# A change to a kernel

A Trainium2 kernel in raw Bass. Each change is traced through the code before it is run; then its result is given, and at the end why.

## The inputs

From the reference program:

~~~python
D_MODEL = 1024
BATCH = 1
SEQ = 256
DEPTH = 1
CHUNK = 64
EPS = 1e-6
A_HEADS = 8
A_DK = 128
A_DV = 128
A_QK = A_HEADS * A_DK
A_V = A_HEADS * A_DV
CONV_W = 4
CONV_CH = 2 * A_QK + A_V
B_HEADS = 8
B_DK = 128
B_DV = 128
B_K = B_HEADS * B_DK
B_V = B_HEADS * B_DV
IN_SPLITS = (A_QK, A_QK, A_V, A_HEADS, A_HEADS, A_V, B_K, B_V, B_K, B_V, D_MODEL, D_MODEL)
IN_WIDTH = 3 * A_QK + 2 * A_V + 2 * A_HEADS + 2 * B_K + 2 * B_V + 2 * D_MODEL
N_KEYS = 128
N_EXPERTS = N_KEYS * N_KEYS
P_HEADS = 8
P_DKEY = 256
P_DHALF = P_DKEY // 2
P_TOPK = 16
P_TOKEN_BLOCK = 128
DEPTH_2 = 2
N_MIXERS = 2
N_POOL_LAYERS = (DEPTH_2 + 1) // 2
N_ATTN_LAYERS = DEPTH_2 // 2
ALPHA = (2.0 * DEPTH_2) ** 0.25
BETA = (8.0 * DEPTH_2) ** -0.25
LN_EPS = 1e-5
POOL_WINDOWS = (2, 4, 8, 16)
N_GROUPS = len(POOL_WINDOWS)
GROUP_W = D_MODEL // N_GROUPS
HEAD_DIM = 64
N_HEADS = D_MODEL // (2 * HEAD_DIM)
V_DIM = 2 * HEAD_DIM
D_ATTN = N_HEADS * V_DIM
Q_BLOCK = 128
NUM_BUCKETS = 32
def setup_inputs(seed=0):
    out = dict(first_inputs(seed))
    for name, value in second_inputs(seed + 1).items():
        if name != "x":
            out[name + "_2"] = value
    return out
def setup_inputs(seed=0):
    import zlib
    import numpy as np
    out = dict(_drawn_inputs(seed))
    spreads = {}
    factors = {'a_onorm': 3.794,
     'b_lower_bound': 4.545,
     'b_onorm': 3.921,
     'final_norm': 2.739,
     'pool_scale_2': 8.0,
     'subln_g_2': 8.0}
    for name, (base, spread) in spreads.items():
        noise = np.random.default_rng([zlib.crc32(name.encode()), seed]).standard_normal(out[name].shape)
        drawn = base * np.exp(spread * noise) if base else spread * noise
        out[name] = jnp.asarray(drawn.astype(out[name].dtype))
    for name, factor in factors.items():
        out[name] = (out[name] * factor).astype(out[name].dtype)
    return out
~~~

## The kernel

This version passes the check below. Parts that the changes do not touch are left out, as marked.

~~~python
from contextlib import ExitStack
import numpy as np
import concourse.bass as bass
from concourse import mybir
F32 = mybir.dt.float32
I32 = mybir.dt.int32
U32 = mybir.dt.uint32
ALU = mybir.AluOpType
ACT = mybir.ActivationFunctionType
AX_X = mybir.AxisListType.X
P = 128
D = 1024
# ... lines 13 to 21 left out
TOPK = 16
P_HEADS = 8
SLOTS = P_HEADS * TOPK
# ... lines 25 to 39 left out
WEIGHTS = [("conv", 6), ("a_gate", 2), ("b_f", 2), ("b_i", 2), ("b_q", 2), ("b_gate", 2), ("g_a", 2),
           ("g_b", 2), ("branch_a", 2), ("branch_b", 2), ("w_out", 2), ("w_pq", 4),
           ("ff0", FF_PANELS), ("down0", DOWN_PANELS), ("qk", 4), ("v", 2), ("w_o", 2),
           ("ff1", FF_PANELS), ("down1", DOWN_PANELS)]
BY_TILE = ("branch_a", "branch_b", "w_out", "w_pq")
_at = [x for x, _ in WEIGHTS].index(BY_TILE[0])
_one = WEIGHTS[_at:_at + len(BY_TILE)]
PLAN = (WEIGHTS[:_at] + [(f"{x}.{m}", n) for m in range(TILES) for x, n in _one]
# ... lines 48 to 54 left out
FIRST, N_PANELS = first_of(PLAN)
IN_WALL, WALL_PANELS = first_of(WEIGHTS)
COUNT = dict(PLAN)
WALL_AT = [IN_WALL[x.split(".")[0]] + q for x, n in PLAN for q in range(n)]
HALF_AT = {}
for _name, _n in PLAN:
    HALF_AT[_name] = sum(n for x, n in PLAN if FIRST[x] < FIRST[_name]
# ... lines 62 to 105 left out
        self.sem = ctx.enter_context(nc.semaphore(name))
# ... lines 107 to 111 left out
        self.sem = ctx.enter_context(nc.semaphore(name))
# ... lines 113 to 140 left out
class Core:
    def __init__(self, nc, ctx, dram):
        self.nc, self.dram = nc, dram
        self.sb = lambda name, shape, dt=F32: ctx.enter_context(nc.sbuf_tensor(name, shape, dt))
        self.panels = self.sb("panels", [P, 2, PANEL])
# ... lines 146 to 156 left out
        self.panel_done = sig("panel_done")
# ... lines 158 to 219 left out
    def part(self, m, n):
        return self.area(PARTS * D * m + D * n, HEADS, P)
    def row(self, m, n):
        return self.area(PARTS * D * m + D * n, D)
    def stream(self, sp, name, less=0):
        first, n = FIRST[name] + 2, min(COUNT[name], N_PANELS - FIRST[name] - 2) - less
        wall = self.dram["wall"]
        at = WALL_AT[first:first + max(n, 0)]
        if n // 2 > 1 and at == list(range(at[0], at[0] + n)):
            pair = wall[at[0]:at[0] + n // 2 * 2].rearrange("(g s) p n -> g s p n", s=2)
            with sp.Fori(0, n // 2) as i:
                for par in range(2):
                    slot = (first + par) % 2
                    sp.wait_ge(self.panel_done.sem, 2 * i + (first + par - 1))
# ... lines 234 to 238 left out
        for q in range(loaded, n):
            slot = (first + q) % 2
            sp.wait_ge(self.panel_done.sem, first + q - 1)
            sp.dma_start(self.panels[:, slot, :], wall[at[q]]).then_inc(self.panel_loaded[slot].sem, 16)
    def restart(self, sp, name):
        for q in range(2):
            at = FIRST[name] + q
            sp.dma_start(self.panels[:, at % 2, :], self.dram["wall"][WALL_AT[at]])\
              .then_inc(self.panel_loaded[at % 2].sem, 16)
    def wait_panel(self, pe, name, i, par):
        first = FIRST[name]
# ... lines 250 to 252 left out
    def products(self, pe, name, actT, channel_major):
        first = FIRST[name]
        base = list(self.bank_uses)
        def body(i, par):
            slot = self.wait_panel(pe, name, i, par)
            w = self.panels[:, slot, :].rearrange("p (k n) -> p k n", k=KC)
            for j in range(2):
# ... lines 260 to 271 left out
                mm.then_inc((self.half_done if j == 0 else self.panel_done).sem, 1)
        pairs(pe, COUNT[name], body)
        self._used(name)
    def _used(self, name):
        first = FIRST[name]
        for q in range(COUNT[name]):
            for j in range(2):
                self.bank_uses[2 * ((first + q) % 2) + j] += 1
    def product_beside(self, pe, n):
# ... lines 281 to 296 left out
        mm.then_inc((self.half_done if j == 0 else self.panel_done).sem, 1)
    def read_beside(self, act, n):
        name, q, j = BESIDE[n]
        bank = 2 * ((FIRST[name] + q) % 2) + j
        done = self.half_done if j == 0 else self.panel_done
        act.wait_ge(done.sem, (HALF_AT[name] if j == 0 else FIRST[name]) + q + 1)
# ... lines 303 to 311 left out
    def product_of_tile(self, pe, name, q, actT, channel_major):
# ... lines 313 to 326 left out
        mm.then_inc(self.panel_done.sem, 1)
    def products_of_tile(self, pe, name, actT, channel_major):
        for q in range(COUNT[name]):
            self.product_of_tile(pe, name, q, actT, channel_major)
    def evacuate(self, eng, name, read, halves=(0, 1)):
        first = FIRST[name]
        def body(i, par):
            slot = (first + par) % 2
            for j in halves:
                done = self.half_done if j == 0 else self.panel_done
# ... lines 337 to 339 left out
        pairs(eng, COUNT[name], body)
# ... lines 341 to 496 left out
def project(c):
# ... lines 498 to 502 left out
    with nc.Block() as block:
# ... lines 504 to 512 left out
            sp.dma_start(c.area(LOW_0, D), c.dram["rows"][ROW["b_low0"]]).then_inc(c.loaded.sem, 16)
            sp.dma_start(c.area(LOW_1, D), c.dram["rows"][ROW["b_low1"]]).then_inc(c.loaded.sem, 16)
# ... lines 515 to 542 left out
        def _(dve):
            dve.memset(raw[:, :, 0:3], 0.0).then_inc(c.next("zeros"), 1)
            def conv(i, par):
                slot = (FIRST["conv"] + par) % 2
# ... lines 547 to 560 left out
                                                               op0=ALU.mult, op1=ALU.add)
                            ins.then_inc(c.dve_chain.next(), 1)
            with dve.Fori(0, COUNT["conv"] // 2) as i:
                c.dve_chain.begin(i, 4 * 2 * CONV_W)
                for par in range(2):
                    conv(i, par)
            c.dve_chain.end(COUNT["conv"] // 2)
            dve.wait_ge(*c.dve_chain.made())
            dve.memset(c.small[:, 700:701], 0.0).then_inc(c.next("conv"), 1)
            dve.wait_ge(*c.loaded.count(128))
    c.loaded.base += 128
    c.end_stage()
class Units:
    def __init__(self, c, names):
        self.c, self.names = c, list(names)
        self.at = {x: i for i, x in enumerate(self.names)}
        assert len(self.at) == len(self.names)
        self.n = 0
    def bank(self, name):
        return 4 + 2 * (self.at[name] % 2)
    def view(self, name, groups=HEADS):
        b = self.bank(name)
        return self.c.ps[:, b:b + 2, :].rearrange("p b (g n) -> p (b g) n", g=groups // 2)
    def emptied(self, name):
        assert self.names[self.n] == name, (name, self.names[self.n])
        u = self.at[name]
        return self.c.pair_read[u % 2].count(u // 2)
    def filled(self):
        u, self.n = self.n, self.n + 1
        return self.c.pair_full[u % 2].sem
    def full(self, name):
        u = self.at[name]
        return self.c.pair_full[u % 2].count(u // 2 + 1)
    def freed(self, name):
        return self.c.pair_read[self.at[name] % 2].sem
    def read_out(self, name):
        u = self.at[name]
        return self.c.pair_read[u % 2].count(u // 2 + 1)
    def close(self):
        n = len(self.names)
        assert self.n == n, (self.n, n)
        for p in range(2):
            self.c.pair_full[p].base += (n + 1 - p) // 2
            self.c.pair_read[p].base += (n + 1 - p) // 2
def norm_gate_act(c, act, o, stat, squared, turn_no):
    act.activation(squared, o, ACT.Square).then_inc(c.next("o_squares"), 1)
    act.wait_ge(*c.count("o_mean", turn_no))
    act.activation(stat[:, 16:24], stat[:, 8:16], ACT.Sqrt).then_inc(c.next("o_root"), 1)
def norm_gate_dve(c, dve, o, gate, which, stat, squared, turn_no, eps=EPS, done=None):
    def step(ins):
        ins.then_inc(c.dve_chain.next(), 1)
        dve.wait_ge(*c.dve_chain.made())
    dve.wait_ge(*c.count("o_squares", turn_no))
    step(dve.tensor_reduce(stat[:, 0:8], squared, AX_X, ALU.add))
    dve.tensor_scalar(stat[:, 8:16], stat[:, 0:8], 1.0 / DH, eps, ALU.mult, ALU.add).then_inc(c.next("o_mean"), 1)
    step(dve.tensor_tensor(o, o, spread(c.onorm[:, which, :], HEADS), ALU.mult))
    dve.wait_ge(*c.count("o_root", turn_no))
    step(dve.reciprocal(stat[:, 24:32], stat[:, 16:24]))
    step(dve.tensor_tensor(o, o, along(stat[:, 24:32], DH), ALU.mult))
    if gate is not None:
        dve.tensor_tensor(gate, gate, o, ALU.mult).then_inc(c.next(done), 1)
def gated_norm_scalar(c, act, of, m, o, stat, squared):
    act.activation(squared, o, ACT.Square).then_inc(c.up(f"{of}_squares"), 1)
    act.wait_ge(*c.at(f"{of}_mean", m))
    act.activation(stat[:, 16:24], stat[:, 8:16], ACT.Sqrt).then_inc(c.up(f"{of}_root"), 1)
def gated_norm_vector(c, dve, of, m, o, gate, which, stat, squared):
    def step(ins):
        ins.then_inc(c.dve_chain.next(), 1)
        dve.wait_ge(*c.dve_chain.made())
    dve.wait_ge(*c.at(f"{of}_squares", m))
    step(dve.tensor_reduce(stat[:, 0:8], squared, AX_X, ALU.add))
    dve.tensor_scalar(stat[:, 8:16], stat[:, 0:8], 1.0 / DH, EPS, ALU.mult, ALU.add)\
       .then_inc(c.up(f"{of}_mean"), 1)
    step(dve.tensor_tensor(o, o, spread(c.onorm[:, which, :], HEADS), ALU.mult))
    step(dve.tensor_tensor(gate, gate, o, ALU.mult))
    dve.wait_ge(*c.at(f"{of}_root", m))
    step(dve.reciprocal(stat[:, 24:32], stat[:, 16:24]))
    dve.tensor_tensor(gate, gate, along(stat[:, 24:32], DH), ALU.mult).then_inc(c.up(f"{of}_done"), 1)
GROUP = 2
ADD_EVERY = 4
DIAG_RING = 8
BEHIND = 3
UV = 2 * D
# ... lines 644 to 650 stand in the diff
        nc = c.nc
        self.c = c
        self.diags = [c.row(0, DIAGS)[:, P * n:P * (n + 1)] for n in range(DIAG_RING)]
        self.experts, self.gates, self.dots_at, self.weights = (
            c.area(KEPT + 256 * n, TILES, SLOTS) for n in range(4))
        sem = lambda name: ctx.enter_context(nc.semaphore(name))
        self.dotted, self.added, self.summed = sem("row_dotted"), sem("row_added"), sem("row_summed")
        self.gelu_made, self.weight_made, self.diag_made = sem("gelu_made"), sem("weight_made"), sem("diag_made")
        flat = c.panels.rearrange("p s n -> p (s n)")
        in_panels = [flat[:, UV * n:UV * (n + 1)] for n in range(4)]
        in_tile0 = [c.area(UV * n, UV) for n in range(4)]
        in_tile1 = [c.area(PARTS * D + D + UV * n, UV) for n in range(3)]
        in_scratch = [c.area(SCRATCH + UV * n, UV) for n in range(6)]
        self.bufs = in_panels + in_tile0 + in_tile1 + in_scratch
        self.row_in = [sem(f"row_in{n}") for n in range(len(self.bufs))]
        self.panel_bufs, end = range(4), 2 * SLOTS
        self.spans = {n: [(0, PANELS_UNTIL), (SLOTS, end)] for n in self.panel_bufs}
        self.spans.update({n: [(CHOICE_FREE, end)] for n in range(4, 7)})
        self.spans.update({7: [(0, end)], 8: [(DELTA_FREE, end)], 9: [(PARTS_FROM, end)], 10: [(PARTS_FROM, end)]})
        self.spans.update({n: [(SLOTS + CHOICE_FREE, end)] for n in range(11, 14)})
        self.spans.update({14: [(DELTA_FREE, end)], 15: [(DELTA_FREE, end)], 16: [(0, end)]})
        self.place()
        self.at_engine = {"pool": 0, "dve": 0, "act": 0, "pe": 0}
    def place(self):
        last = {n: n - len(self.bufs) for n in range(len(self.bufs))}
        turns = [0] * len(self.bufs)
        self.buf_of, self.before, self.turn = [], [], []
        for r in range(2 * SLOTS):
            if r == PANELS_UNTIL:
                self.panel_slots = [last[n] for n in self.panel_bufs]
            free = [n for n in last if any(a <= r < b for a, b in self.spans[n])]
            n = min(free, key=last.get)
            self.buf_of.append(n)
            self.before.append(last[n])
            last[n] = r
            turns[n] += 1
            self.turn.append(turns[n])
    def of_pe(self, r):
        return r - -(-r // ADD_EVERY)
    def wait_used(self, eng, r):
        if r % ADD_EVERY == 0:
            eng.wait_ge(self.added, r // ADD_EVERY + 1)
        else:
            eng.wait_ge(self.summed, self.of_pe(r) + 1)
    def gpsimd(self, pool):
        for r in range(2 * SLOTS):
            m, q = divmod(r, SLOTS)
            if q % QUARTER == 0:
                pool.wait_ge(*self.c.at("experts_named", m, q // QUARTER + 1))
            if q == CHOICE_FREE:
                pool.wait_ge(*self.c.at("experts_named", m, 4))
            if r == SLOTS:
                pool.wait_ge(self.c.panel_done.sem, FIRST["w_pq.1"] + COUNT["w_pq.1"])
            if r == DELTA_FREE:
                pool.wait_ge(*self.c.at("delta_done", 1))
            if r == PARTS_FROM:
                pool.wait_ge(*self.c.at("hgrn_done", 1))
            if self.before[r] >= 0:
                self.wait_used(pool, self.before[r])
            pool.indirect_dma_start(
                out=self.bufs[self.buf_of[r]], out_offset=None, in_=self.c.dram["expert_uv"],
                in_offset=bass.IndirectOffsetOnAxis(ap=self.experts[:, m, q:q + 1].bitcast(U32), axis=0),
            ).then_inc(self.row_in[self.buf_of[r]], 16)
    def vector(self, dve):
        for r in range(2 * SLOTS + BEHIND):
            if r < 2 * SLOTS:
                self.dot(dve, r)
            if r >= BEHIND and (r - BEHIND) % ADD_EVERY == 0:
                self.add(dve, r - BEHIND)
            yield r + 1
    def dot(self, dve, r):
        m, q = divmod(r, SLOTS)
        u = self.bufs[self.buf_of[r]][:, 0:D]
        dve.wait_ge(self.row_in[self.buf_of[r]], 16 * self.turn[r])
        dve.scalar_tensor_tensor(out=u, in0=u, scalar=1.0, in1=self.c.row(m, H2), op0=ALU.mult, op1=ALU.mult,
                                 accum_out=self.dots_at[:, m, q:q + 1]).then_inc(self.dotted, 1)
    def add(self, dve, r):
        m, q = divmod(r, SLOTS)
        v = self.bufs[self.buf_of[r]][:, D:UV].rearrange("p (a b) -> p a b", b=P)
        y = self.y(m)
        dve.wait_ge(self.weight_made, r + 1)
        if q == 0:
            dve.wait_ge(self.c.panel_done.sem, FIRST[f"w_pq.{m}"] + COUNT[f"w_pq.{m}"])
            ins = dve.tensor_scalar(y, v, self.weights[:, m, q:q + 1], None, ALU.mult)
        else:
            dve.wait_ge(self.added, r // ADD_EVERY)
            ins = dve.scalar_tensor_tensor(out=y, in0=v, scalar=self.weights[:, m, q:q + 1], in1=y,
                                           op0=ALU.mult, op1=ALU.add)
        ins.then_inc(self.added, 1)
    def y(self, m):
        return self.c.xT[:, :, m * P:(m + 1) * P]
    def scalar(self, act):
        for r in range(2 * SLOTS + BEHIND):
            if r % GROUP == GROUP - 1 and r < 2 * SLOTS:
                m, q = divmod(r + 1 - GROUP, SLOTS)
                if q % QUARTER == 0:
                    act.wait_ge(*self.c.at("gates_made", m, q // QUARTER + 1))
                self.weigh(act, r + 1 - GROUP)
            yield r + 1
    def weigh(self, act, first):
        m, q = divmod(first, SLOTS)
        act.wait_ge(self.dotted, first + GROUP)
        hidden = self.dots_at[:, m, q:q + GROUP]
        act.activation(hidden, hidden, ACT.Gelu).then_inc(self.gelu_made, 1)
        act.wait_ge(self.gelu_made, first // GROUP + 1)
        for k in range(GROUP):
            act.activation(self.weights[:, m, q + k:q + k + 1], self.gates[:, m, q + k:q + k + 1], ACT.Copy,
                           scale=self.dots_at[:, m, q + k:q + k + 1]).then_inc(self.weight_made, 1)
        for k in range(GROUP):
            r = first + k
            if r % ADD_EVERY == 0:
                continue
            act.wait_ge(self.weight_made, r + 1)
            if self.of_pe(r) >= DIAG_RING:
                act.wait_ge(self.summed, self.of_pe(r) + 1 - DIAG_RING)
            act.activation(self.diags[self.of_pe(r) % DIAG_RING], self.c.mat("ident"), ACT.Copy,
                           scale=self.weights[:, m, q + k:q + k + 1]).then_inc(self.diag_made, 1)
    def tensor(self, pe):
        for r in range(2 * SLOTS + BEHIND):
            if r >= BEHIND and (r - BEHIND) % ADD_EVERY:
                self.sum(pe, r - BEHIND)
            yield r + 1
    def sum(self, pe, r):
        m, q = divmod(r, SLOTS)
        v = self.bufs[self.buf_of[r]][:, D:UV]
        banks = [1 - m, 3 - m]
        if q == 1:
            for b in banks:
                pe.wait_ge(self.c.bank_read[b].sem, self.c.bank_uses[b])
        pe.wait_ge(self.diag_made, self.of_pe(r) + 1)
        for half, b in enumerate(banks):
            mm = pe.matmul(self.c.ps[:, b, :], self.diags[self.of_pe(r) % DIAG_RING],
                           v[:, half * HALF:(half + 1) * HALF], start=(q == 1), stop=(q == SLOTS - 1))
        mm.then_inc(self.summed, 1)
def finish_vector(c, dve):
    rows = c.experts
    for m in range(TILES):
        end = (m + 1) * SLOTS
# ... lines 789 to 806 left out
CHOOSE_UNITS = {f"scores{j}": [f"scores{j}"] for j in range(4)}
# ... lines 808 to 819 left out
        self.S = slot(STATE_A)
# ... lines 821 to 986 left out
    ones, ident, after = c.mat("ones"), c.mat("ident"), c.mat("after")
# ... lines 988 to 1089 left out
        self.S = slot(STATE_B)
# ... lines 1091 to 1101 left out
    act.activation(t.k_t, t.f, ACT.Copy, scale=-1.0, bias=1.0).then_inc(c.up("k_b"), 1)
# ... lines 1103 to 1227 left out
        pe.wait_ge(*un.emptied(name(f"o.{ch}")))
        for h in range(HEADS):
            out = un.view(name(f"o.{ch}"))[:, h, :]
            pe.matmul(out, t.q_dec[:, h, :], t.S[:, h, :], start=True, stop=False)
            mm = pe.matmul(out, t.a_qk[r, h, :], t.v[r, h, :], start=False, stop=True)
        mm.then_inc(un.filled(), 1)
        heads(f"s.{ch}", lambda h: t.k_dec[r, h, :], lambda h: t.v[r, h, :])
        yield f"os{ch}"
        pe.wait_ge(*un.read_out(name(f"s.{ch}")))
    yield "gate"
class Tile:
    def __init__(self, c, m):
        base = SCRATCH if m else 0
        slot = lambda n, *shape: c.area(base + D * n, *shape)
        self.o_a, self.o_b, self.g_a, self.g_b = (c.row(m, a) for a in (GATE_A, GATE_B, MIX_A, MIX_B))
        self.aT, self.bT, self.mixT = (slot(n, KC, P) for n in (1, 2, 3))
        self.norm_row, self.squared = slot(4, D), slot(5, D)
        self.h2, self.x = c.row(m, H2), c.x[:, m, :]
        self.h2T = c.xT[:, :, m * P:(m + 1) * P]
        self.stat = c.small[:, 400 + 4 * m:404 + 4 * m]
        at = lambda n, *shape: c.area(base + 512 * n, *shape)
        self.qT = [at(n, 4, P) for n in (0, 1)]
        self.scores = [at(n, 4, N_KEYS) for n in (2, 3)]
        self.keys = slot(2, 2 * P_HEADS, N_KEYS)
        self.left, self.cand = at(8, 4, N_KEYS), at(9, 2, TOPK * TOPK)
        self.cand_left, self.hot = at(10, 2, TOPK * TOPK), at(8, 2, TOPK, TOPK)
        tops = base + 512 * 11
        self.top, self.best = c.area(tops, 4, TOPK), c.area(tops + 128, 2, TOPK)
        self.top_at, self.best_at = c.area(tops + 64, 4, TOPK), c.area(tops + 160, 2, TOPK)
        self.half_at = [c.area(tops + 192 + 32 * n, 2, TOPK) for n in range(2)]
        self.named = [c.area(tops + 256 + 32 * n, 2, TOPK) for n in range(2)]
        self.top_key = c.area(tops + 320, 4, TOPK)
        self.iota, self.total = c.small[:, IOTA:IOTA + TOPK], c.small[:, 408 + 8 * m:416 + 8 * m]
        self.experts = c.area(KEPT, TILES, SLOTS)[:, m]
        self.gates = c.area(KEPT + 256, TILES, P_HEADS, TOPK)[:, m]
        self.first = FIRST[f"branch_a.{m}"]
        self.names = [f"{x}.{m}" for x in ("branch_a", "branch_b", "w_out")]
        self.pq = f"w_pq.{m}"
        self.un = lambda name: f"choose{m}.{name}"
def tile_tensor(c, m, pe):
    t, un = Tile(c, m), c.un
    pe.wait_ge(*c.at("delta_done", m))
    turn_tile(c, pe, t.o_a)
    yield "turn_a"
    pe.wait_ge(*c.at("hgrn_done", m))
    turn_tile(c, pe, t.o_b)
    turned_b = [(b, c.bank_uses[b]) for b in (0, 2)]
    yield "turn_b"
    c.products_of_tile(pe, t.names[0], t.aT, channel_major=False)
    yield "a"
    for b, n in turned_b:
        pe.wait_ge(c.bank_read[b].sem, n)
    c.products_of_tile(pe, t.names[1], t.bT, channel_major=False)
    c.uses_at[f"mix.{m}"] = list(c.bank_uses)
    yield "b"
    pe.wait_ge(*c.at("mix", m))
    turn_tile(c, pe, t.g_a)
    yield "mix"
    wait_turned_tile_read(c, pe)
    c.products_of_tile(pe, t.names[2], t.mixT, channel_major=False)
    c.uses_at[f"out.{m}"] = list(c.bank_uses)
    yield "out"
    pe.wait_ge(*c.at("h2", m))
    turn_tile(c, pe, t.h2)
    yield "norm"
    wait_turned_tile_read(c, pe)
    pq_at = {}
    def project(j):
        c.product_of_tile(pe, t.pq, j, t.h2T, channel_major=True)
        bank = 2 * ((FIRST[t.pq] + j) % 2)
        pq_at[j] = bank, c.bank_uses[bank]
        if j == 3:
            c.uses_at[f"pq.{m}"] = list(c.bank_uses)
    def score(j):
        x = t.un(f"scores{j}")
        if j == 0:
            pe.wait_ge(*c.keys_loaded.count(16 * (m + 1)))
        bank, n = pq_at[j]
        pe.wait_ge(c.bank_read[bank].sem, n)
        pe.wait_ge(*un.emptied(x))
        for k in range(4):
            mm = pe.matmul(un.view(x)[:, k, :], t.qT[j % 2][:, k, :], t.keys[:, 4 * j + k, :], start=True, stop=True)
        mm.then_inc(un.filled(), 1)
    project(0)
    yield "pq0"
    score(0)
    yield "scores0"
    for j in range(4):
        if j < 3:
            project(j + 1)
            yield f"pq{j + 1}"
            score(j + 1)
            yield f"scores{j + 1}"
        yield f"top{j}"
        yield f"best{j}"
        yield f"name{j}"
def tile_scalar(c, m, act):
    t, un = Tile(c, m), c.un
    if m:
        act.wait_ge(*c.at("hgrn_done", m))
    yield "turn_a"
    if m == 0:
        act.wait_ge(*c.at("hgrn_done", m))
    read_turned_tile(c, act, t.aT, 4 * m)
    yield "turn_b"
    read_turned_tile(c, act, t.bT, 4 * m + 1)
    yield "a"
    yield "b"
    read_turned_tile(c, act, t.mixT, 4 * m + 2)
    yield "mix"
    yield "out"
    for b in (0, 2):
        act.wait_ge(c.bank_read[b].sem, c.uses_at[f"out.{m}"][b])
    act.activation(t.squared, t.x, ACT.Square, accum_out=t.stat[:, 0:1]).then_inc(c.up("x_squares"), 1)
    act.wait_ge(*c.at("x_mean", m))
    act.activation(t.stat[:, 2:3], t.stat[:, 1:2], ACT.Sqrt).then_inc(c.up("x_root"), 1)
    read_turned_tile(c, act, t.h2T, 4 * m + 3)
    yield "norm"
    def project(j):
        act.wait_ge(c.panel_done.sem, FIRST[t.pq] + j + 1)
        bank = 2 * ((FIRST[t.pq] + j) % 2)
        if j >= 2:
            act.wait_ge(*un.full(t.un(f"scores{j - 2}")))
        act.activation(t.qT[j % 2], c.ps[:, bank, :].rearrange("p (k t) -> p k t", k=4),
                       ACT.Copy).then_inc(c.bank_read[bank].sem, 1)
    def score(j):
        x = t.un(f"scores{j}")
        act.wait_ge(*un.full(x))
        if j >= 2:
            act.wait_ge(*c.at("best_less_max", m, j - 1))
        act.activation(t.scores[j % 2], un.view(x)[:, 0:4, :], ACT.Copy).then_inc(un.freed(x), 1)
    project(0)
    yield "pq0"
    score(0)
    yield "scores0"
    for j in range(4):
        if j < 3:
            project(j + 1)
            yield f"pq{j + 1}"
            score(j + 1)
            yield f"scores{j + 1}"
        yield f"top{j}"
        act.wait_ge(*c.at("best_less_max", m, j + 1))
        gates = t.gates[:, 2 * j:2 * j + 2, :]
        act.activation(gates, gates, ACT.Exp).then_inc(c.up("gate_exp"), 1)
        yield f"best{j}"
        yield f"name{j}"
def tile_vector(c, m, dve):
    t, un, chain = Tile(c, m), c.un, c.dve_chain
    def step(ins):
        ins.then_inc(chain.next(), 1)
        dve.wait_ge(*chain.made())
    yield "turn_a"
    yield "turn_b"
    for n, gate in enumerate((t.g_a, t.g_b)):
        for q in range(2):
            dve.wait_ge(c.panel_done.sem, t.first + 2 * n + q + 1)
            bank = 2 * ((t.first + q) % 2)
            at = gate[:, q * HALF:(q + 1) * HALF]
            dve.tensor_tensor(at, at, c.ps[:, bank, :], ALU.mult).then_inc(c.bank_read[bank].sem, 1)
        if n == 0:
            yield "a"
    for b in (0, 2):
        dve.wait_ge(c.bank_read[b].sem, c.uses_at[f"mix.{m}"][b])
    dve.tensor_tensor(t.g_a, t.g_a, t.g_b, ALU.add).then_inc(c.up("mix"), 1)
    yield "b"
    yield "mix"
    for q in range(2):
        dve.wait_ge(c.panel_done.sem, t.first + 4 + q + 1)
        bank = 2 * ((t.first + q) % 2)
        at = c.x[:, m, q * HALF:(q + 1) * HALF]
        dve.tensor_tensor(at, at, c.ps[:, bank, :], ALU.add).then_inc(c.bank_read[bank].sem, 1)
    yield "out"
    dve.wait_ge(*c.at("x_squares", m))
    dve.tensor_scalar(t.stat[:, 1:2], t.stat[:, 0:1], 1.0 / D, EPS, ALU.mult, ALU.add).then_inc(c.up("x_mean"), 1)
    dve.wait_ge(*c.at("x_root", m))
    step(dve.reciprocal(t.stat[:, 3:4], t.stat[:, 2:3]))
    dve.wait_ge(*c.norm_row_loaded.count(16 * (m + 1)))
    dve.scalar_tensor_tensor(out=t.h2, in0=t.x, scalar=t.stat[:, 3:4], in1=t.norm_row,
                             op0=ALU.mult, op1=ALU.mult).then_inc(c.up("h2"), 1)
    yield "norm"
    yield "pq0"
    yield "scores0"
    def top16(values, left, top, at, groups):
        at = at.bitcast(U32)
        for g in range(groups):
            dve.max(top[:, g, 0:8], values[:, g, :]).then_inc(chain.next(), 1)
        dve.wait_ge(*chain.made())
        for g in range(groups):
            dve.match_replace(left[:, g, :], top[:, g, 0:8], values[:, g, :], LOWEST).then_inc(chain.next(), 1)
            dve.max_index(at[:, g, 0:8], top[:, g, 0:8], values[:, g, :]).then_inc(chain.next(), 1)
        dve.wait_ge(*chain.made())
        for g in range(groups):
            dve.max(top[:, g, 8:16], left[:, g, :]).then_inc(chain.next(), 1)
        dve.wait_ge(*chain.made())
        for g in range(groups):
            dve.max_index(at[:, g, 8:16], top[:, g, 8:16], left[:, g, :]).then_inc(chain.next(), 1)
        dve.wait_ge(*chain.made())
    pairs_of = t.top.rearrange("p (h s) k -> p h s k", s=2)
    keys_of = t.top_key.rearrange("p (h s) k -> p h s k", s=2)
    shape = [P, 2, TOPK, TOPK]
    where = t.best_at.bitcast(U32)
    halves = [x.bitcast(U32) for x in t.named]
    for j in range(4):
        if j < 3:
            yield f"pq{j + 1}"
            yield f"scores{j + 1}"
        gates, total = t.gates[:, 2 * j:2 * j + 2, :], t.total[:, 2 * j:2 * j + 2]
        dve.wait_ge(*un.read_out(t.un(f"scores{j}")))
        top16(t.scores[j % 2], t.left, t.top, t.top_at, 4)
        step(dve.tensor_tensor(t.cand.rearrange("p h (a b) -> p h a b", a=TOPK),
                               pairs_of[:, :, 0, :].unsqueeze(3).broadcast_to(shape),
                               pairs_of[:, :, 1, :].unsqueeze(2).broadcast_to(shape), ALU.add))
        yield f"top{j}"
        top16(t.cand, t.cand_left, t.best, t.best_at, 2)
        dve.tensor_tensor(gates, t.best, t.best[:, :, 0:1].broadcast_to([P, 2, TOPK]),
                          ALU.subtract).then_inc(c.up("best_less_max"), 1)
        yield f"best{j}"
        dve.tensor_scalar(halves[0], where, 4, None, ALU.logical_shift_right).then_inc(chain.next(), 1)
        dve.tensor_scalar(halves[1], where, TOPK - 1, None, ALU.bitwise_and).then_inc(chain.next(), 1)
        step(dve.tensor_copy(t.top_key, t.top_at.bitcast(U32)))
        for n in range(2):
            dve.tensor_copy(t.half_at[n], halves[n]).then_inc(chain.next(), 1)
        dve.wait_ge(*chain.made())
        for n in range(2):
            spot = t.half_at[n].unsqueeze(3).broadcast_to(shape)
            lists = keys_of[:, :, n, :].unsqueeze(2).broadcast_to(shape)
            step(dve.tensor_tensor(t.hot, spot, t.iota.unsqueeze(1).unsqueeze(1).broadcast_to(shape),
                                   ALU.is_equal))
            step(dve.tensor_tensor(t.hot, t.hot, lists, ALU.mult))
            step(dve.tensor_reduce(t.named[n], t.hot, AX_X, ALU.add))
        step(dve.scalar_tensor_tensor(out=t.named[0], in0=t.named[0], scalar=float(N_KEYS), in1=t.named[1],
                                      op0=ALU.mult, op1=ALU.add))
        dve.tensor_copy(t.experts[:, QUARTER * j:QUARTER * (j + 1)].bitcast(U32),
                        t.named[0].rearrange("p h k -> p (h k)")).then_inc(c.up("experts_named"), 1)
        dve.wait_ge(*c.at("gate_exp", m, j + 1))
        step(dve.tensor_reduce(total, gates, AX_X, ALU.add))
        step(dve.reciprocal(total, total))
        dve.wait_ge(*c.at("experts_named", m, j + 1))
        dve.tensor_tensor(gates, gates, along(total, TOPK), ALU.mult).then_inc(c.up("gates_made"), 1)
        yield f"name{j}"
def beside_tensor(c, pe):
    for n in range(len(BESIDE)):
        c.product_beside(pe, n)
        if BESIDE[n][1:] == (1, 1):
            c.uses_at[BESIDE[n][0]] = list(c.bank_uses)
        yield n
def beside_scalar(c, act):
    for n in range(len(BESIDE)):
        c.read_beside(act, n)
        yield n
def mixers_sync(c, sp):
    rows = c.experts
    for name in ("b_f", "b_i", "b_q", "b_gate", "g_a", "g_b"):
        c.stream(sp, name)
    for m in range(TILES):
        t = Tile(c, m)
        if m:
            for r in rows.panel_slots:
                rows.wait_used(sp, r)
            c.restart(sp, t.names[0])
        sp.wait_ge(*c.at("hgrn_done", m))
        sp.dma_start(t.norm_row, c.dram["rows"][ROW["norm2"]]).then_inc(c.norm_row_loaded.sem, 16)
        for name in t.names:
            c.stream(sp, name)
        sp.wait_ge(c.panel_done.sem, FIRST[t.pq])
        sp.dma_start(t.keys, c.dram["sub_keys"]).then_inc(c.keys_loaded.sem, 16)
        c.stream(sp, t.pq, less=2)
    sp.wait_ge(*c.at("delta_done", 1))
    c.load_ahead(sp, c.area(FINAL_G, D), c.dram["rows"][ROW["final_norm"]])
def mixers_order():
    order, slots = [], [0]
    def part(of, *stops):
        for stop in stops:
            order.append((of, stop))
    def rows(n, most=SLOTS):
        n = min(n, most - slots[0])
        if n > 0:
            slots[0] += n
            order.append(("rows", slots[0]))
    beside = iter(range(len(BESIDE)))
    def panel(n=1):
        for _ in range(n):
            order.append(("beside", next(beside)))
    panel()
    part("delta0", "norm")
    panel()
    part("delta0", "turn")
    part("delta0", "decay")
    panel()
    part("delta0", "kk")
    panel()
    part("hgrn0", "f")
    part("delta0", "P0", "XY0")
    panel()
    for l in range(1, LEVELS):
        part("delta0", f"P{l}")
        panel()
        part("delta0", f"XY{l}")
        panel()
    part("delta0", "uw")
    panel()
    for ch in range(2):
        part("delta0", f"ws{ch}", f"os{ch}")
    panel()
    part("delta0", "gate")
    part("hgrn0", "k_t")
    part("delta1", "norm")
    panel()
    part("hgrn0", "span0")
    part("delta1", "turn")
    part("hgrn0", "a0")
    part("delta1", "decay", "kk")
    panel()
    for l in range(1, LEVELS):
        part("hgrn0", f"span{l}")
        panel()
        part("hgrn0", f"a{l}")
    part("hgrn0", "ends")
    part("tile0", "turn_a")
    part("hgrn0", "os0", "os1")
    part("delta1", "P0", "XY0")
    part("hgrn0", "gate")
    part("delta1", "P1")
    part("tile0", "turn_b", "a")
    part("delta1", "XY1")
    part("tile0", "b")
    part("delta1", "P2")
    part("tile0", "mix")
    part("delta1", "XY2")
    part("tile0", "out")
    part("delta1", "P3")
    part("tile0", "norm")
    part("delta1", "XY3")
    part("tile0", "pq0", "scores0", "pq1", "scores1", "top0")
    part("delta1", "P4")
    part("tile0", "best0")
    part("delta1", "XY4")
    part("tile0", "name0", "pq2", "scores2")
# ... lines 1567 to 1578 stand in the diff
    part("hgrn1", "span0")
    rows(3)
    part("hgrn1", "a0")
    rows(3)
    for l in range(1, LEVELS):
        part("hgrn1", f"span{l}")
        rows(3)
        part("hgrn1", f"a{l}")
        rows(3)
    part("hgrn1", "ends")
    rows(3)
    for ch in range(2):
        part("hgrn1", f"os{ch}")
        rows(3)
    part("hgrn1", "gate")
    rows(3)
    part("tile1", "turn_a")
    rows(3)
    part("tile1", "turn_b")
    rows(PANELS_UNTIL + 4 - slots[0])
    part("tile1", "a")
    rows(4)
    part("tile1", "b")
    rows(4)
    part("tile1", "mix")
    rows(2)
    part("tile1", "out")
    rows(4)
    part("tile1", "norm")
    rows(2)
    part("tile1", "pq0", "scores0")
    rows(2)
    part("tile1", "pq1", "scores1")
    rows(2)
    for j in range(4):
        part("tile1", f"top{j}")
        rows(2)
        part("tile1", f"best{j}")
        rows(2)
        part("tile1", f"name{j}")
        rows(1)
        if j < 2:
            part("tile1", f"pq{j + 2}", f"scores{j + 2}")
            rows(1)
    rows(SLOTS + 8 - slots[0], SLOTS + 8)
    part("finish", 0)
    rows(2 * SLOTS, 2 * SLOTS + BEHIND)
    part("finish", 1)
    return order
def units_in(order):
    units = []
    for of, stop in order:
        table = {"delta": DELTA_UNITS, "hgrn": HGRN_UNITS, "tile": CHOOSE_UNITS}.get(of[:-1], {})
        units += [f"{'choose' if of.startswith('tile') else of[:-1]}{of[-1]}.{x}" for x in table.get(stop, [])]
    return units
def walk(order, programs):
    for of, stop in order:
        if of in programs:
            for reached in programs[of]:
                if reached == stop:
                    break
            else:
                raise AssertionError((of, stop))
def mixers(c):
    nc, order = c.nc, mixers_order()
    c.un = Units(c, units_in(order))
    with nc.Block() as block:
        @block.tensor
        def _(pe):
            programs = {"rows": c.experts.tensor(pe), "beside": beside_tensor(c, pe)}
            for m in range(TILES):
                programs.update({f"delta{m}": delta_tensor(c, m, pe), f"hgrn{m}": hgrn_tensor(c, m, pe),
                                 f"tile{m}": tile_tensor(c, m, pe)})
            walk(order, programs)
        @block.sync
        def _(sp):
            mixers_sync(c, sp)
        @block.gpsimd
        def _(pool):
            c.experts.gpsimd(pool)
        @block.scalar
        def _(act):
            programs = {"rows": c.experts.scalar(act), "beside": beside_scalar(c, act)}
            for m in range(TILES):
                programs.update({f"delta{m}": delta_scalar(c, m, act), f"hgrn{m}": hgrn_scalar(c, m, act),
                                 f"tile{m}": tile_scalar(c, m, act)})
            walk(order, programs)
        @block.vector
        def _(dve):
            programs = {"rows": c.experts.vector(dve), "finish": finish_vector(c, dve)}
            for m in range(TILES):
                programs.update({f"delta{m}": delta_vector(c, m, dve), f"hgrn{m}": hgrn_vector(c, m, dve),
                                 f"tile{m}": tile_vector(c, m, dve)})
            walk(order, programs)
    c.un.close()
    c.turned.base += 16
    for name, n in c.risen.items():
        assert n == TILES * PER_TILE.get(name, 1) or n == 1, (name, n)
def pooling(c):
    nc = c.nc
    mats = c.area(POOL_AT, TILES * len(WINDOWS), T)
    w = c.area(POOL_AT + 8 * T, 2 * len(WINDOWS), 2 * P)
    scale, pooled = c.area(POOL_AT + 8 * T + 16 * P, D), c.area(6 * D, KC, T)
    mixed = c.area(8 * D, TILES, D)
    with nc.Block() as block:
        @block.sync
        def _(sp):
            c.restart(sp, "ff0")
            c.load_norm_rows(sp, "mix0")
        @block.tensor
        def _(pe):
            pe.wait_ge(c.pool_loaded.sem, 48)
            for n in range(KC):
                for m in range(TILES):
                    mm = pe.matmul(c.ps[:, n // 2, (n % 2) * T:(n % 2 + 1) * T], c.x[:, m, n * P:(n + 1) * P],
                                   mats[:, m * len(WINDOWS) + n // 2, :], start=(m == 0), stop=(m == TILES - 1))
                if n % 2:
                    mm.then_inc(c.next("pooled"), 1)
            for m in range(TILES):
                for g in range(len(WINDOWS)):
                    pe.wait_ge(*c.count("pooled_read", g + 1))
                    for k in range(2):
                        mm = pe.matmul(c.ps[:, 4 + 2 * m + g // 2, (g % 2) * T:(g % 2 + 1) * T],
                                       pooled[:, 2 * g + k, m * P:(m + 1) * P], w[:, 2 * g + k, :],
                                       start=(k == 0), stop=(k == 1))
                mm.then_inc(c.next("mixed"), 1)
# ... lines 1705 to 1722 left out
def feed_forward(c, i):
# ... lines 1724 to 1727 left out
    uses, first = list(c.bank_uses), FIRST[up]
    with nc.Block() as block:
# ... lines 1730 to 1735 left out
        def _(pe):
            c.products(pe, up, c.xT, channel_major=True)
            for n in range(FF_T):
# ... lines 1739 to 1750 left out
                if n % 4 == 3 or n == FF_T - 1:
                    mm.then_inc(c.panel_done.sem, 1)
# ... lines 1753 to 1759 left out
        def _(dve):
# ... lines 1761 to 1765 left out
            dve.wait_ge(c.panel_done.sem, FIRST[down] + COUNT[down])
# ... lines 1767 to 1772 left out
def attention(c):
# ... lines 1774 to 1789 left out
    with nc.Block() as block:
# ... lines 1791 to 1839 left out
        def _(act):
# ... lines 1841 to 1846 left out
            for m in range(TILES):
                act.wait_ge(*c.count("s_less_top", m + 1))
                act.activation(s[m], s[m], ACT.Exp).then_inc(c.next("p"), 1)
                for j in range(2):
                    done, at = (c.half_done, HALF_AT["v"]) if j == 0 else (c.panel_done, FIRST["v"])
                    act.wait_ge(done.sem, at + m + 1)
                    bank = 2 * ((FIRST["v"] + m) % 2) + j
# ... lines 1854 to 1918 left out
def build(nc, dram, out):
    with ExitStack() as ctx:
# ... lines 1921 to 1923 left out
        project(c)
# ... lines 1925 to 1937 left out
def laid_out(inputs):
# ... lines 1939 to 1943 left out
    wall += [panel_columns(a[n][0]) for n in ("w_branch_a", "w_branch_b", "w_out", "w_pq")]
# ... lines 1945 to 1957 left out
    rows = [a["b_lower_bound"][0], a["b_lower_bound"][1], a["norm2"][0], a["final_norm"], a["pool_scale_2"][0]]
# ... lines 1959 to 1996 left out
~~~

## The check

Each version is built for the chip and then run in the instruction-level simulator with its race detector on. The run must end, and the outputs must be finite and agree with the reference within bounds. A version can fail by a data race, a semaphore race, a deadlock, NaN or inf, wrong values, a read of memory that it has not written, or a refusal by the build. The simulator fills memory that was never written with NaN and refuses most reads of bytes that still belong to an earlier tile.

## Change 1, to the kernel above

~~~diff
--- before.py
+++ after.py
@@ -644,7 +644,7 @@
 PANELS_UNTIL = 64
 PARTS_FROM = 64
 CHOICE_FREE = 40
-DELTA_FREE = 0
+DELTA_FREE = 26
 QUARTER = SLOTS // 4
 class Experts:
     def __init__(self, c, ctx):
@@ -1567,12 +1567,16 @@
     part("delta1", "P5")
     part("tile0", "top1", "best1", "name1", "pq3", "scores3")
     part("delta1", "XY5", "uw")
+    rows(5)
     part("tile0", "top2")
     part("delta1", "ws0", "os0")
+    rows(3)
     part("tile0", "best2", "name2")
     part("delta1", "ws1", "os1")
+    rows(5)
     part("tile0", "top3")
     part("delta1", "gate")
+    rows(4)
     part("tile0", "best3", "name3")
     part("hgrn1", "f", "k_t")
     rows(4)
~~~

### Trace

1. The hunks.
   - Hunk 1: `DELTA_FREE` goes from 0 to 26. It moves the Pool wait on `delta_done` and the span start of row buffers 8, 14 and 15. `place()` therefore reassigns buffers.
   - Hunk 2: `rows(5)`, `rows(3)`, `rows(5)`, `rows(4)` go into the order before `name3`. Rows 0 to 16 now step on DVE, ACT and PE between parts of tile 0 and delta 1. They touch PSUM banks 1 and 3, the `diags` ring, `y(0)` in `xT`, and `row_in`, `added` and `summed`.

2. Placement for the first trips. There are 4 + 4 + 3 + 6 = 17 buffers, with `last[n] = n - 17`. At r = 0 the open spans are 0..3 (`(0, PANELS_UNTIL)`), 7 and 16. `min(free, key=last.get)` gives row 0 buffer 0, row 1 buffer 1, row 2 buffer 2, row 3 buffer 3, row 4 buffer 7, row 5 buffer 16. Row 6 returns to buffer 0 with `before` = 0 and waits `added` ≥ 1. Row 25 is the last under the narrow set. At row 26 buffers 8, 14 and 15 open.

3. Does the recycling stall the engines? Row 6 needs add(0), which sits at DVE step 3, and dot(6) is at step 6. Row 7 needs sum(1), at PE step 4. Each use comes before the dot that needs the refill, so the chain runs.

4. Does the earlier row work wait for something later in the order? add(0) waits `panel_done` for `w_pq.0` plus 4; `pq3` precedes `rows(5)` on PE, so that is met. ACT's weigh(0) waits `gates_made` 1, raised in `name0`. sum(1) waits `bank_read` of banks 1 and 3. The tile products' readers use `2 * ((FIRST[t.pq] + j) % 2)`, banks 0 and 2, `Units` uses 4 to 7, and the beside panels are all earlier in the order. No cycle shows in the printed lines.

5. Pool waits at r = 0, run by hand. `q % QUARTER == 0` gives `pool.wait_ge(*self.c.at("experts_named", 0, 1))`. `q == CHOICE_FREE` is false, `r == SLOTS` is false, and `r == DELTA_FREE` is now false until 26. `before[0]` is -17, so `wait_used` is skipped. The only gate on the gather of row 0 is the first `experts_named`, raised by DVE in `name0`.

6. Whose bytes is buffer 0? `in_panels = [flat[:, UV * n:UV * (n + 1)] ...]` is the weight panel store. `w.rearrange` of a panel as KC × 512 gives 4096 columns, so buffers 0 and 1 are panel slot 0, and buffers 2 and 3 are slot 1. `w_pq.0` has four panels. The printed plan counts are 2, 4 and 6, and the four products of a tile are even in number; taking `FIRST` even, j = 0 and 2 lie in slot 0, and j = 1 and 3 in slot 1. With odd parity the slots only swap.

7. When are panels 2 and 3 loaded and read? `c.stream(sp, t.pq, less=2)` loads exactly these two: panel 2 after `panel_done` reaches FIRST + 1, panel 3 after FIRST + 2. PE reads them in `project(2)` (`pq2`) and `project(3)` (`pq3`). The order list has `"name0", "pq2", "scores2"` and then `pq3` after `name1`.

8. Does `experts_named` 1 imply that `pq2` or `pq3` has finished? `name0` on DVE depends on `scores0`, `gate_exp` and delta 1 up to XY4, all before `pq2` on PE. Nothing in that chain waits for panel 2 or 3. The Trainium skill's overview states that engines run in parallel and synchronize only through semaphores, so list order gives nothing here.

9. What closed this with `DELTA_FREE = 0`? Pool then waited at row 0 for `delta_done` 1, which follows delta 1's `XY5`, `uw` and `os` products. PE issues those after `pq3`, and its matmuls complete in program order, as the skill's TensorE page says. That wait transitively covered the panels. Moved to row 26, it leaves rows 0 to 3 with no order against the panel loads and `pq2`/`pq3` reads. Rows 0 to 3 cover both slots whole.

10. Other places. Buffer 7 starts at 6144; tile 0's choice scratch ends at 512·11 + 320 + 64 = 6016, so they are disjoint. Buffer 16 lies in scratch whose delta 1 use is set on lines left out. `xT` of tile 0 is closed by the `panel_done` wait in add(0).

11. Weighing. The gather into `panels` against the PE reads, and against the SP load of panels 2 and 3, is unordered on every schedule. Overwritten weights could also give wrong values, but the race is met first. The forecast is a data race on the panels.

Verdict before the run: it fails with a data race (chance of passing: 4 in 100).

### Result

The version failed with a data race.

~~~text
RaceCondition: Single-core race (core 0)
WRITE(panels) without proper synchronization with prior op READ(panels) which is PE instruction #1199, but this WRITE is only synchronized with PE instructions through #1198. The current op is SDMA packets on SWDGE queue 0 (qPoolDynamic) engines 0,1,2,3,4,5,6,7,8,9,10,11,12,13,14,15 (#0 on engine 0).
Prior Instruction I-2199 :  PE Matmult wait:S[bank_read0]>=20 out=[dt.float32@ps_set:[[4096, 128], [1, 128]]] in=[dt.float32@xT_set:[[2048, 128], [1, 128]], dt.float32@panels_set:[[8192, 128], [1, 128]]] start_tensor_calc=True stop_tensor_calc=False tile_size=(128, 128) tile_position=(0, 0) 
Current Instruction I-3536 :  PL DMACopy out=[dt.float32@panels_set:[[8192, 128], [1, 2048]]] in=[dt.float32@in_expert_uv_set:[[2048, 16384], [1, 2048]], dt.uint32@main_set+34816:[[35840, 128], [1, 1]], R[Pool_last_index_3534]] queue=qPoolDynamic mode=Copy oob_is_err=True cce_op=AluOpType.bypass single_packet=False ant_dge_precooked=False  update:S[row_in0]+=16
~~~

## Trying a fix

Steps 8 and 9 found it. The `panels` write at offset 0 is row 0's gather into buffer 0; PE #1199, waiting `bank_read0` ≥ 20, likely opens `pq2`. Pool is ordered only through #1198. Row 0 needs `panel_done` at `FIRST["w_pq.0"] + COUNT["w_pq.0"]`, covering all four panel buffers.

~~~diff
--- before.py
+++ after.py
@@ -700,6 +700,6 @@
             if q == CHOICE_FREE:
                 pool.wait_ge(*self.c.at("experts_named", m, 4))
-            if r == SLOTS:
-                pool.wait_ge(self.c.panel_done.sem, FIRST["w_pq.1"] + COUNT["w_pq.1"])
+            if q == 0:
+                pool.wait_ge(self.c.panel_done.sem, FIRST[f"w_pq.{m}"] + COUNT[f"w_pq.{m}"])
             if r == DELTA_FREE:
                 pool.wait_ge(*self.c.at("delta_done", 1))
~~~

At row 0 Pool now waits for `pq3`, whose matmuls follow every earlier panel read and the loads PE waited for. Row 128 keeps its old wait. PE reaches `pq3` before `rows(5)`, and `pq3` needs no row, so no cycle arises. The remaining risk is what the old `delta_done` wait also covered: buffers 7 and 16 and the `diags` ring, whose other users stand partly on left-out lines. Their spans already start at 0, which favours a pass. Chance of passing: 82 in 100.

The patched version deadlocked.

~~~text
DeadlockException: Deadlock detected!
simulate(): machine quiescent with 22 timeline(s) still parked — deadlock:
  core 0 I-2753: parked on DeviceAcquire { device: Engine { engine: PE, component: WAIT_STAGE }, role: OTHER, parts: DeviceParts { mask: 65535, mode: 0 } }
  core 0 I-2753: parked on SemWait { wait: SyncWait { sync_type: semaphore, id: 127, ant_name: Some("diag_made"), wait_mode: sem_ge_imm, wait_value: Some(49), wait_reg: None }, receive_overhead_ns: 29 }
  core 0 I-2754: parked on DeviceAcquire { device: Engine { engine: PE, component: WAIT_STAGE }, role: OTHER, parts: DeviceParts { mask: 65535, mode: 0 } }
  core 0 I-2756: parked on DeviceAcquire { device: Engine { engine: PE, component: WAIT_STAGE }, role: OTHER, parts: DeviceParts { mask: 65535, mode: 0 } }
[cut]
~~~

### A second try, on top of the first

The panel race is gone, and a deadlock it hid shows; the message is cut after the PE lines. `diag_made` 49 belongs to row 65, since 65 - 17 = 48, summed at step 68. `P0` to `P5` give `LEVELS` = 6, so the steps before hgrn1's `gate` count 17 + 4 + 6 + 30 + 3 + 6 = 66, where the kernel above had 49. The second `rows(3)` after `os1` thus runs `dot(64)` and `dot(65)`. Pool holds row 64 at `PARTS_FROM` until `hgrn_done` 1, likely raised by DVE in `gate`, behind `dot(64)`. ACT cannot weigh 64 and 65, and PE waits. Change 1's four `rows` calls pushed row 64 ahead. Step 4 missed it. At most `PARTS_FROM` rows may precede `gate`; capping there keeps all four calls and the wait.

~~~diff
--- before.py
+++ after.py
@@ -1594,5 +1594,5 @@
     for ch in range(2):
         part("hgrn1", f"os{ch}")
-        rows(3)
+        rows(min(3, PARTS_FROM - slots[0]))
     part("hgrn1", "gate")
     rows(3)
~~~

The count goes 60, 63, 64 before `gate`, so row 63 is the last dot there; then 67 and 70. Tile 1's `restart` needs panel rows through 63 used, and PE reaches sum(63) at step 66, before `a`. The later negative `rows` argument does nothing. By the printed steps the total stays below 128 until tile 1 is chosen. A race on buffer 16, or on the early `diags` ring behind the left-out lines, could still show. Chance of passing: 85 in 100.

The patched version passed the check.

The pass confirms that waiting for `w_pq.0` orders row 0 and that capping at `PARTS_FROM` ends the deadlock; the first hunk also ran alone and met the deadlock, the cap never ran without the first hunk, and the patched version was not run on a chip. It cures both. Given up: row 0's start before `pq3`, and two rows before hgrn1's `gate`. The first try's "so no cycle arises" holds of its own wait alone: another cycle stood already, and its "remaining risk" left that out. Its "Their spans" fits buffers 7 and 16; `diags` has none. That `gate` raises `hgrn_done` was guessed at left-out lines, and the printed part of the deadlock message shows waits of PE only, none of Pool, DVE or ACT.

## Why change 1 failed

The deciding rule of the race is in the skill's overview: engines are ordered by semaphores only. Before the change `delta_done` 1 at row 0 covered `pq2` and `pq3`, since PE issues delta 1's later products after `pq3`. The `q == 0` wait names that need directly and leaves `delta_done` at row 26. A chip could be harmed too: expert rows can replace weights still to be read.

The second fault has its own rule. PE, ACT and DVE each take their instructions in the order of `mixers_order()`, and `dot` of a row holds DVE until its gather has landed, so a part in which DVE raises a semaphore may not stand behind a row whose gather needs that semaphore. At most `PARTS_FROM` rows may therefore precede hgrn1's `gate`. Before the change the smaller row count kept to this; nothing in the order enforced it. The cap does for the two `rows` calls after `os0` and `os1`, which is enough with the 60 rows ahead of them here, and Pool's wait for `hgrn_done` 1 stays.

The trace in hindsight. The forecast of a data race was right. Steps 5 to 9 decided it: row 0's lone gate, the panel slots, and `pq2` after `name0`. The row width in the message confirms step 6's 4096 columns per panel, and the bank agrees with the even parity assumed there.

Step 8 is loose in one point: `name0` waits for `gate_exp` only after it has raised `experts_named`, so `gate_exp` is not in the chain behind Pool's wait; the conclusion stands.

Step 4 saw no cycle in the printed lines, and step 3 let the chain run. Both looked at the first rows and stopped before row 64. The count of rows ahead of hgrn1's `gate`, set against `PARTS_FROM`, would have pointed to the deadlock that the race hid, if `hgrn_done` is raised in `gate`.

Steps 8 and 9 rested on left-out lines of delta 1, and step 10 left buffer 16 open there; the patched version leaves that buffer's span alone and passed. The race of the gather against SP's load of panels 2 and 3, named in step 11, was not reported; the patched version lacks it, since its `panel_done` wait follows the products that read those panels.

To carry over. When a change delays a wait at the head of a queue, list every buffer that the earlier position protected, directly or through another engine's order, here the weight panels still awaiting `pq2` and `pq3`, and check that a remaining wait covers each last read and write. When a change adds rows early in the order, recount each later threshold, here `PARTS_FROM`, against the part that must raise its semaphore.
